# Stick-breaking attention: pre-summed decay terms of key blocks 1 to 3 for the first key block, with new rest buffers and semaphores, and changes on all four compute engines

A Trainium2 kernel in raw Bass, reviewed for correctness before it was run.

## The reference

~~~python
import jax, jax.numpy as jnp
from jax import lax
import numpy as np
D_MODEL = 1024
BATCH = 1
SEQ = 512
DEPTH = 2
ATT_HEAD_DIM = 64
ATT_DIM = D_MODEL // 2
ATT_HEADS = ATT_DIM // ATT_HEAD_DIM
Q_BLOCK = 128
CONV_DIM = D_MODEL // 2
CONV_WIDTH = 3
POOL_WINDOWS = (2, 4, 8, 16)
N_POOL_GROUPS = len(POOL_WINDOWS)
POOL_DIM = D_MODEL // 2
POOL_GROUP_DIM = POOL_DIM // N_POOL_GROUPS
N_BRANCHES = 3
BRANCH_DIM = D_MODEL // 2
IN_COLS = 3 * ATT_DIM + 3 * CONV_DIM + POOL_DIM + N_BRANCHES * D_MODEL
PEER_HEADS = 8
N_KEYS = 128
N_EXPERTS = N_KEYS * N_KEYS
PEER_QUERY_DIM = 256
PEER_HALF_DIM = PEER_QUERY_DIM // 2
PEER_TOPK = 16
PEER_TOKEN_CHUNK = 128
PLE_DIM = 256
RMS_EPS = 1e-6
kernel_name = "hybrid_stickbreak_conv_pool_peer"
def rmsnorm(x, g):
    xf = x.astype(jnp.float32)
    y = xf * lax.rsqrt(jnp.mean(xf * xf, axis=-1, keepdims=True) + RMS_EPS)
    return (y * g.astype(jnp.float32)).astype(x.dtype)
def stick_breaking_attention(q, k, v):
    b, h, s, dh = q.shape
    nb = s // Q_BLOCK
    scale = dh ** -0.5
    q_blocks = q.reshape(b, h, nb, Q_BLOCK, dh).transpose(2, 0, 1, 3, 4)
    k_pos = jnp.arange(s)
    def block(args):
        blk, q_blk = args
        q_pos = blk * Q_BLOCK + jnp.arange(Q_BLOCK)
        mask = k_pos[None, :] < q_pos[:, None]
        z = jnp.einsum('bhqd,bhkd->bhqk', q_blk, k).astype(jnp.float32) * scale
        log_beta = jax.nn.log_sigmoid(z)
        log_stay = jnp.where(mask, jax.nn.log_sigmoid(-z), 0.0)
        log_remain = lax.cumsum(log_stay, axis=3, reverse=True) - log_stay
        w = jnp.where(mask, jnp.exp(log_beta + log_remain), 0.0)
        return jnp.einsum('bhqk,bhkd->bhqd', w.astype(v.dtype), v)
    out = lax.map(block, (jnp.arange(nb), q_blocks))
    return out.transpose(1, 2, 0, 3, 4).reshape(b, h, s, dh)
def causal_short_conv(u, w):
    s = u.shape[1]
    up = jnp.pad(u, ((0, 0), (CONV_WIDTH - 1, 0), (0, 0)))
    return sum(w[j] * up[:, j:j + s] for j in range(CONV_WIDTH))
def causal_pool_mixer(u, pool_w):
    s = u.shape[1]
    pos = jnp.arange(s)
    outs = []
    for gi, win in enumerate(POOL_WINDOWS):
        ug = u[..., gi * POOL_GROUP_DIM:(gi + 1) * POOL_GROUP_DIM].astype(jnp.float32)
        cs = jnp.cumsum(ug, axis=1)
        shifted = jnp.pad(cs, ((0, 0), (win, 0), (0, 0)))[:, :s]
        count = jnp.minimum(pos + 1, win).astype(jnp.float32)
        pooled = (cs - shifted) / count[None, :, None] - ug
        outs.append(jnp.einsum('bsc,cd->bsd', pooled.astype(u.dtype), pool_w[gi]))
    return jnp.concatenate(outs, axis=-1)
def peer_ffn(xn, w_query, sub_keys, expert_u, expert_v):
    b, s, d = xn.shape
    q = jnp.einsum('bsd,dn->bsn', xn, w_query).reshape(b, s, PEER_HEADS, 2, PEER_HALF_DIM)
    scores = jnp.einsum('bshpc,hpkc->bshpk', q, sub_keys).astype(jnp.float32)
    half_vals, half_idx = lax.top_k(scores, PEER_TOPK)
    cand_vals = (half_vals[..., 0, :, None] + half_vals[..., 1, None, :]).reshape(
        b, s, PEER_HEADS, PEER_TOPK * PEER_TOPK)
    cand_idx = (half_idx[..., 0, :, None] * N_KEYS + half_idx[..., 1, None, :]).reshape(
        b, s, PEER_HEADS, PEER_TOPK * PEER_TOPK)
    top_vals, top_pos = lax.top_k(cand_vals, PEER_TOPK)
    expert_idx = jnp.take_along_axis(cand_idx, top_pos, axis=-1)
    gates = jax.nn.softmax(top_vals, axis=-1)
    n_chunks = (b * s) // PEER_TOKEN_CHUNK
    n_sel = PEER_HEADS * PEER_TOPK
    xc = xn.reshape(n_chunks, PEER_TOKEN_CHUNK, d)
    ic = expert_idx.reshape(n_chunks, PEER_TOKEN_CHUNK, n_sel)
    gc = gates.reshape(n_chunks, PEER_TOKEN_CHUNK, n_sel).astype(xn.dtype)
    def chunk(args):
        x_t, i_t, g_t = args
        u = jnp.take(expert_u, i_t, axis=0)
        act = jax.nn.gelu(jnp.einsum('ted,td->te', u, x_t)) * g_t
        return jnp.einsum('te,ted->td', act, jnp.take(expert_v, i_t, axis=0))
    return lax.map(chunk, (xc, ic, gc)).reshape(b, s, d)
def setup_inputs(seed: int = 0) -> dict:
    key = jax.random.key(seed)
    ks = jax.random.split(key, 20)
    def nrm(k, shape, scale):
        return jax.random.normal(k, shape, jnp.float32) * scale
    return {
        "x": nrm(ks[0], (BATCH, SEQ, D_MODEL), 1.0),
        "p": nrm(ks[1], (DEPTH, BATCH, SEQ, PLE_DIM), 1.0),
        "norm_mix": 1.0 + nrm(ks[2], (DEPTH, D_MODEL), 0.02),
        "w_in": nrm(ks[3], (DEPTH, D_MODEL, IN_COLS), D_MODEL ** -0.5),
        "q_norm": 1.0 + nrm(ks[4], (DEPTH, ATT_HEAD_DIM), 0.02),
        "k_norm": 1.0 + nrm(ks[5], (DEPTH, ATT_HEAD_DIM), 0.02),
        "conv_w": nrm(ks[6], (DEPTH, CONV_WIDTH, CONV_DIM), CONV_WIDTH ** -0.5),
        "pool_w": nrm(ks[7], (DEPTH, N_POOL_GROUPS, POOL_GROUP_DIM, POOL_GROUP_DIM), POOL_GROUP_DIM ** -0.5),
        "pool_scale": 1.0 + nrm(ks[8], (DEPTH, POOL_DIM), 0.02),
        "w_branch": nrm(ks[9], (DEPTH, N_BRANCHES, BRANCH_DIM, D_MODEL), BRANCH_DIM ** -0.5),
        "w_out": nrm(ks[10], (DEPTH, D_MODEL, D_MODEL), D_MODEL ** -0.5),
        "norm_ffn": 1.0 + nrm(ks[11], (DEPTH, D_MODEL), 0.02),
        "w_query": nrm(ks[12], (DEPTH, D_MODEL, PEER_HEADS * PEER_QUERY_DIM), D_MODEL ** -0.5),
        "sub_keys": nrm(ks[13], (DEPTH, PEER_HEADS, 2, N_KEYS, PEER_HALF_DIM), PEER_HALF_DIM ** -0.5),
        "expert_u": nrm(ks[14], (DEPTH, N_EXPERTS, D_MODEL), D_MODEL ** -0.5),
        "expert_v": nrm(ks[15], (DEPTH, N_EXPERTS, D_MODEL), PEER_HEADS ** -0.5),
        "norm_ple": 1.0 + nrm(ks[16], (DEPTH, D_MODEL), 0.02),
        "w_ple_gate": nrm(ks[17], (DEPTH, D_MODEL, D_MODEL), D_MODEL ** -0.5),
        "w_ple_proj": nrm(ks[18], (DEPTH, PLE_DIM, D_MODEL), PLE_DIM ** -0.5),
    }
def reference(x, p, norm_mix, w_in, q_norm, k_norm, conv_w, pool_w, pool_scale, w_branch,
              w_out, norm_ffn, w_query, sub_keys, expert_u, expert_v, norm_ple,
              w_ple_gate, w_ple_proj):
    b, s, _ = x.shape
    splits = np.cumsum([ATT_DIM, ATT_DIM, ATT_DIM, CONV_DIM, CONV_DIM, CONV_DIM, POOL_DIM])
    h = x
    for i in range(DEPTH):
        xn = rmsnorm(h, norm_mix[i])
        proj = jnp.einsum('bsd,dn->bsn', xn, w_in[i])
        q, k, v, cb, cc, cu, pu, gate_logits = jnp.split(proj, splits, axis=-1)
        def heads(t):
            return t.reshape(b, s, ATT_HEADS, ATT_HEAD_DIM).transpose(0, 2, 1, 3)
        qh = rmsnorm(heads(q), q_norm[i])
        kh = rmsnorm(heads(k), k_norm[i])
        att = stick_breaking_attention(qh, kh, heads(v))
        att = att.transpose(0, 2, 1, 3).reshape(b, s, ATT_DIM)
        conv = cb * causal_short_conv(cc * cu, conv_w[i])
        pool = causal_pool_mixer(pu, pool_w[i]) * pool_scale[i]
        branches = jnp.stack([att, conv, pool], axis=2)
        branch_d = jnp.einsum('bsjc,jcd->bsjd', branches, w_branch[i])
        gates = jax.nn.sigmoid(gate_logits.reshape(b, s, N_BRANCHES, D_MODEL))
        mixed = jnp.sum(gates * branch_d, axis=2)
        h = h + jnp.einsum('bsd,de->bse', mixed, w_out[i])
        h = h + peer_ffn(rmsnorm(h, norm_ffn[i]), w_query[i], sub_keys[i], expert_u[i], expert_v[i])
        ple_gate = jax.nn.sigmoid(jnp.einsum('bsd,de->bse', rmsnorm(h, norm_ple[i]), w_ple_gate[i]))
        h = h + ple_gate * jnp.einsum('bsr,rd->bsd', p[i], w_ple_proj[i])
    return h
_drawn_inputs = setup_inputs
def setup_inputs(seed=0):
    import zlib
    import numpy as np
    out = dict(_drawn_inputs(seed))
    spreads = {}
    factors = {'q_norm': 4.365, 'k_norm': 4.07, 'pool_scale': 2.696, 'norm_ple': 32.829}
    for name, (base, spread) in spreads.items():
        noise = np.random.default_rng([zlib.crc32(name.encode()), seed]).standard_normal(out[name].shape)
        drawn = base * np.exp(spread * noise) if base else spread * noise
        out[name] = __import__('jax').numpy.asarray(drawn.astype(out[name].dtype))
    for name, factor in factors.items():
        out[name] = (out[name] * factor).astype(out[name].dtype)
    return out
~~~

## The kernel before

This version passed the check below.

Parts that the change does not touch are left out, as marked.

~~~python
import concourse.bass as bass
from concourse import mybir
from contextlib import ExitStack, contextmanager
P = 128
D, SEQ, DEPTH = 1024, 512, 2
DC = D // P
DH, SCALE_ROOT = 64, 8.0
NBLK = SEQ // P
PAIRS = 4
GROUPS = 4
NB = 3
HP, NK, TOPK = 16, 128, 16
PH = HP // 2
SLOTS = PH * TOPK
EPS = 1e-6
RING, RAW, AHEAD = 8, 4, 4
EG = 4
NG = NK // EG
MT = 3
M = MT * P
N_MIX = 0
N_GATE = N_MIX + 8 * PAIRS
N_BR = N_GATE + NB * DC
N_OUT = N_BR + NB * DC // 2
N_QRY = N_OUT + DC
N_U = N_QRY + HP
N_V = N_U + NK
N_PT = N_V + NK
N_PLE = N_PT + 4
T = N_PLE + DC
assert T % RING == 0 and N_U % RING == 4 and N_V % RING == 4
EARLY = 15
LAST_E = 2 * (EARLY - 1)
X_ODD = N_U + EARLY * EG
X_END = X_ODD + 12 * (EARLY - 1)
assert X_END + 7 * EG == N_PT and NG == 2 * EARLY + 2
TURNS = ((12, 8), (12, 19), (9, 29))
HOT_E, POOL_E, LAST_T = 36, 124, 116
EXP_TAIL = 110
V_MIX = 0
V_BR = V_MIX + 8 * PAIRS
V_OUT = V_BR + NB * DC
V_QRY = V_OUT + DC
V_ADD = V_QRY + HP
V_ALL = V_ADD + DC
X_READ = (NB + 2) * (DC - 1)
A_U = NB * DC
EARLY_PJ = 4
A_PLE = A_U + NK
A_ALL = A_PLE + DC
assert V_ALL % 4 == 0
C_GAIN = 0
C_QG = C_GAIN + DEPTH * 3 * DC
C_KG = C_QG + DEPTH
C_CW = C_KG + DEPTH
C_PS = C_CW + DEPTH * GROUPS * 3
C_WIN = C_PS + DEPTH * GROUPS
C_CNT = C_WIN + GROUPS
C_EPS = C_CNT + GROUPS * 16
C_QEPS = C_EPS + 1
NVEC = C_QEPS + 1
TB = 32
NTB = M // TB
QUADS = M // 4
HOT_END = HOT_E + QUADS * 2 // 3
HOT_PARTS = ((HOT_E, (EARLY * EG - HOT_E) // 8), (EARLY * EG, (HOT_END - EARLY * EG) // 8))
assert TB // 4 == DC and HOT_END < EXP_TAIL < LAST_T and (POOL_E - AHEAD) % 8 == 0
def quads_at(e):
    k = (e - HOT_E) % 8
    first = (e - HOT_E) // 8 * 12 + k // 2 * 3 + k % 2 * 2
    return range(first, first + 2 - k % 2)
DVE_LAYER, DVE_PAIR, DVE_TURN = 205, 12, 2
LOWEST = -3.0e38
class Steps:
    def __init__(self, eng, sem, passed):
        self.eng, self.sem, self.base, self.k, self.passed = eng, sem, 0, 0, passed
    def link(self, ins, apart=False):
        self.k += 1
        ins.then_inc(self.sem, 1)
        self.eng.wait_ge(self.sem, self.base + self.k)
        if apart:
            self.eng.sem_inc(self.passed, 1)
    @contextmanager
    def loop(self, trips, per, start=0):
        base, k = self.base, self.k
        with self.eng.Fori(start, start + trips) as i:
            self.base, self.k = i * per + (base + k - start * per), 0
            yield i
            assert self.k == per, f"steps in this loop: {self.k}"
        self.base, self.k = base, k + trips * per
def trunk_kernel(nc, xT, stream, keys, vec, out):
    f32, f32r, u32 = mybir.dt.float32, mybir.dt.float32r, mybir.dt.uint32
    ALU, ACT, AX = mybir.AluOpType, mybir.ActivationFunctionType, mybir.AxisListType
    gate_table = nc.dram_tensor("gate_table", (NTB, P, NK * TB), f32, kind="Internal").ap()
    early = nc.dram_tensor("early", (P, NK, SEQ), f32, kind="Internal").ap()
# ... lines 96 to 103 left out
    KB = 1024
# ... lines 105 to 124 left out
    brh = sb("brh", o_x, [P, 2, GROUPS, SEQ], f32r)
    brl = sb("brl", o_x + 16 * KB, [P, 2, GROUPS, SEQ], f32r)
    sq = sb("sq", o_t + 39 * KB, [P, 2, SEQ])
    sqs = sb("sqs", o_t + 36 * KB, [P, SEQ])
    rs = [sb("rs_mix", o_t + 29 * KB // 2, [P, SEQ]), sb("rs_ffn", o_t + 36 * KB + 512, [P, SEQ]), sb("rs_ple", o_t + 8 * KB, [P, SEQ])]
    rs2 = sb("rs2", o_t + 12800, [P, SEQ])
    rsT = sb("rsT", o_c + 3776, [P, NBLK])
    xn = [sb(f"xn{c}", o, [P, SEQ]) for c, o in enumerate(
        [o_r + 24 * KB + 2 * KB * c for c in range(4)] + [o_t + 32 * KB, o_t + 34 * KB, o_t + 39 * KB, o_t + 41 * KB])]
    def packed(name, off, dt=f32):
        return [sb(f"{name}{s}", off + 4 * sum(SEQ - z * P for z in range(s)), [P, SEQ - s * P], dt) for s in range(NBLK)]
    attS = [packed(f"attS{h}_", o_r + 5 * KB * h) for h in range(2)]
    attSl = [packed(f"attSl{h}_", o_r + 5 * KB * h, f32r) for h in range(2)]
    attW = [packed(f"attW{h}_", o_r + 5 * KB * h) for h in range(2)]
    attSh = [packed(f"attSh{h}_", o_r + (10 + 5 * h) * KB, f32r) for h in range(2)]
    vT = sb("vT", o_t + 33 * KB // 2, [P, SEQ])
    qrs = sb("qrs", o_r + 20 * KB, [P, SEQ])
    ksq = sb("ksq", o_r + 22 * KB, [P, SEQ])
    qb = sb("qb", o_r + 24 * KB, [P, SEQ])
    kb = sb("kb", o_r + 26 * KB, [P, SEQ])
    vb = sb("vb", o_r + 28 * KB, [P, NBLK, P])
    ccb = sb("ccb", o_r + 30 * KB, [P, SEQ])
    uc = sb("uc", o_t, [P, 2 + SEQ])
    pw = sb("pw", o_t + 2112, [P, 5, 16 + SEQ])
    pfirst = sb("pfirst", o_t + 2112 + 10560, [P, 16])
    pv = sb("pv", o_r + 20 * KB, [P, SEQ])
    ph = sb("ph", o_r + 24 * KB, [P, SEQ], f32r)
    pl = sb("pl", o_r + 22 * KB, [P, SEQ], f32r)
    BR = sb("BR", o_b, [P, NB, GROUPS, SEQ])
    G3 = sb("G3", o_r, [P, NB, DC, SEQ])
    mh = sb("mh", o_r + 16 * KB, [P, DC, SEQ], f32r)
# ... lines 156 to 160 left out
    SC = sb("SC", o_t, [P, NBLK, HP, NK])
# ... lines 162 to 179 left out
    LB = sb("LB", o_r + 24 * KB, [P, 2, 4, 2, NK], f32r)
# ... lines 181 to 201 left out
    with ctx:
        banks = ctx.enter_context(nc.psum_tensor("banks", [P, 8, SEQ], f32))
# ... lines 204 to 208 left out
        def sem(name):
            return ctx.enter_context(nc.semaphore(name))
# ... lines 211 to 222 left out
        const_ready = sem("const_ready")
        passed = sem("passed")
        sq_ready, sq_used, root_ready = sem("sq_ready"), sem("sq_used"), sem("root_ready")
        xn_ready, xh_ready, xl_ready, x_read = sem("xn_ready"), sem("xh_ready"), sem("xl_ready"), sem("x_read")
        rs_ready, rs_turned = sem("rs_ready"), sem("rs_turned")
        gate_scaled, ple_scaled, pj_out = sem("gate_scaled"), sem("ple_scaled"), sem("pj_out")
        ple_added = sem("ple_added")
        scale_ready, square_ready = sem("scale_ready"), sem("square_ready")
        qk_sq, qk_ssq, qk_root, qk_ready = sem("qk_sq"), sem("qk_ssq"), sem("qk_root"), sem("qk_ready")
        v_turned, v_ready = sem("v_turned"), sem("v_ready")
        def two(name):
            return [sem(f"{name}{h}") for h in range(2)]
        z_ready, abs_ready, ln_ready, sp_ready = two("z_ready"), two("abs_ready"), two("ln_ready"), two("sp_ready")
        sp_masked, arg_ready, w_ready, w_masked = two("sp_masked"), two("arg_ready"), two("w_ready"), two("w_masked")
        sp_hi, sp_lo, signs_ready = two("sp_hi"), two("sp_lo"), sem("signs_ready")
        pv_ready, pv_taken = sem("pv_ready"), sem("pv_taken")
        pooled, pooled_hi, pooled_lo = sem("pooled"), sem("pooled_hi"), sem("pooled_lo")
        br_hi, br_lo, mix_ready, mix_hi, mix_lo = sem("br_hi"), sem("br_lo"), sem("mix_ready"), sem("mix_hi"), sem("mix_lo")
        sc_high = sem("sc_high")
        keys_hi, keys_lo, qh_ready, scores_out, sc_ready = sem("keys_hi"), sem("keys_lo"), sem("qh_ready"), sem("scores_out"), sem("sc_ready")
        top_ready, ex_ready, slots_ready, turned, tabs_ready = sem("top_ready"), sem("ex_ready"), sem("slots_ready"), sem("turned"), sem("tabs_ready")
        found_ready = sem("found_ready")
        hot_ready, hot_added, gates_low = sem("hot_ready"), sem("hot_added"), sem("gates_low")
        hot_used = sem("hot_used")
        staged = sem("staged")
        table_out = [sem("table_out0"), sem("table_out1")]
        gate_in = [sem("gate_in0"), sem("gate_in1")]
        early_in, early_out = [sem("early_in0"), sem("early_in1")], [sem("early_out0"), sem("early_out1")]
        a_ready, ah_ready, al_ready = sem("a_ready"), sem("ah_ready"), sem("al_ready")
        exp_ready, dve_step, pool_step = two("exp_ready"), sem("dve_step"), sem("pool_step")
        block = ctx.enter_context(nc.Block())
        def score_bank(k):
            return 6 if k == HP - 2 else 4 - k % 2 * 2
        def late_bank(m):
            return bank[(1, 0, 7, 3)[m - EARLY_PJ]]
# ... lines 258 to 291 left out
        def _(pool):
# ... lines 293 to 304 left out
            pool.affine_select(out=negtri[:, :], in_=negones[:, :], compare_op=ALU.is_ge, fill=0.0,
                               base=0, pattern=[[-1, P]], channel_multiplier=1).then_inc(const_ready, 1)
            def keep_later(buf, sb_, done):
                d = buf[sb_][:, 0:P]
                pool.affine_select(out=d, in_=d, compare_op=ALU.is_gt, fill=0.0,
                                   base=0, pattern=[[1, P]], channel_multiplier=-1).then_inc(done, 1)
            def gather_squares(o):
                pool.wait_ge(sq_ready, o * DC + 2)
                pool.tensor_tensor(sqs[:, :], sq[:, 0, :], sq[:, 1, :], ALU.add).then_inc(sq_used, 2)
                for c in range(2, DC - 1):
                    pool.wait_ge(sq_ready, o * DC + c + 1)
                    pool.wait_ge(sq_used, 2 + o * DC + c)
                    pool.tensor_tensor(sqs[:, :], sqs[:, :], sq[:, c % 2, :], ALU.add).then_inc(sq_used, 1)
            gather_squares(0)
            with pool.Fori(0, DEPTH) as l:
                with pool.Fori(0, PAIRS) as b:
                    a = l * (4 * PAIRS) + b * 4
                    for h in range(2):
                        for i, s in enumerate(reversed(range(NBLK))):
                            pool.wait_ge(sp_ready[h], a + i + 1)
                            apart(pool)
                            keep_later(attS[h], s, sp_masked[h])
                    for h in range(2):
                        for i, s in enumerate(reversed(range(NBLK))):
                            pool.wait_ge(w_ready[h], a + i + 1)
                            apart(pool)
                            keep_later(attW[h], s, w_masked[h])
                gather_squares(l * 3 + 1)
                def split(k, i=0):
                    n = l * T + i * 8 + k
                    pool.wait_ge(hi_split, n + 1)
                    pool.tensor_tensor(lo[k % RING][:, :], raw[k % RAW][:, :], hi[k % RING][:, :].bitcast(f32),
                                       ALU.subtract).then_inc(lo_split, 1)
                pool.wait_ge(lo_split, RAW + l * T + N_U + AHEAD)
                apart(pool)
                with pool.Fori(0, (POOL_E - AHEAD) // 8) as c:
                    for k in range(8):
# ... lines 342 to 367 left out
        def _(act):
# ... lines 369 to 375 left out
            def split(l, k, i=0):
# ... lines 377 to 379 left out
                act.wait_ge(tile_done, n + 1)
                act.activation(hi[k % RING][:, 0:w], raw[k % RAW][:, 0:w], ACT.Copy).then_inc(hi_split, 1)
            def square(l, k, c):
                if k == 0:
# ... lines 384 to 390 left out
            def round_h(l, k, c):
                gain = vt[:, bass.ds(l * (3 * DC) + C_GAIN + k * DC + c, 1)]
                act.activation(xh[:, c, :], hT[:, c, :], ACT.Copy, scale=gain).then_inc(xh_ready, 1)
            def root(l, k):
                act.wait_ge(sq_used, 2 + (l * 3 + k) * DC + DC)
# ... lines 396 to 409 left out
            act.wait_ge(const_ready, 1)
            act.activation(tri_r[:, :], negtri[:, :], ACT.Copy).then_inc(signs_ready, 1)
            act.activation(ones_r[:, :], negones[:, :], ACT.Copy).then_inc(signs_ready, 1)
            with act.Fori(0, DEPTH) as l:
                root(l, 0)
                act.wait_ge(scale_ready, l + 1)
                act.activation(rs2[:, :], rs[0][:, :], ACT.Square).then_inc(square_ready, 1)
                with act.Fori(0, PAIRS) as b:
# ... lines 418 to 431 left out
                    split(l, 6, b)
                    a = l * (4 * PAIRS) + b * 4
                    def decay(h):
                        for i, s in enumerate(in_turn):
                            act.wait_ge(abs_ready[h], a + i + 1)
                            act.activation(attS[h][s][:, :], attS[h][s][:, :], ACT.Exp, scale=-1.0)\
                               .then_inc(exp_ready[h], 1)
                    def logs(h):
                        for i, s in enumerate(reversed(range(NBLK))):
                            act.wait_ge(exp_ready[h], a + (1, 3, 3, 4)[i])
                            act.activation(attS[h][s][:, :], attS[h][s][:, :], ACT.Ln, bias=1.0)\
                               .then_inc(ln_ready[h], 1)
                    def high_sums(h):
                        for i, s in enumerate(reversed(range(NBLK))):
                            act.wait_ge(sp_masked[h], a + i + 1)
                            act.activation(attSh[h][s][:, :], attS[h][s][:, :], ACT.Copy).then_inc(sp_hi[h], 1)
                    def weights(h):
                        act.wait_ge(arg_ready[h], l * PAIRS + b + 1)
                        for s in reversed(range(NBLK)):
                            act.activation(attW[h][s][:, :], att[h][s], ACT.Exp).then_inc(w_ready[h], 1)
                    decay(0)
                    logs(0)
                    decay(1)
                    high_sums(0)
                    logs(1)
                    high_sums(1)
                    split(l, 7, b)
                    weights(0)
                    split(l, 8, b)
                    weights(1)
                    act.wait_ge(pooled, l * PAIRS + b + 1)
                    act.activation(ph[:, :], pv[:, :], ACT.Copy).then_inc(pooled_hi, 1)
                    split(l, 9, b)
                    split(l, 10, b)
# ... lines 466 to 479 left out
                for c in range(GROUPS):
                    act.wait_ge(x_read, l * X_READ + (NB - 1) * (DC - 1) + c + 1)
                    act.activation(brh[:, 0, c, :], BR[:, 0, c, :], ACT.Copy).then_inc(br_hi, 1)
                squash(NB - 1, DC - 1)
                split(l, N_GATE + DC - 1 + AHEAD, NB - 1)
                for j in range(NB):
# ... lines 486 to 489 left out
                    for c in range(GROUPS if j else 0):
                        act.activation(brh[:, j % 2, c, :], BR[:, j, c, :], ACT.Copy).then_inc(br_hi, 1)
                    if j > 0:
                        for k in range(DC // 2):
                            split(l, N_BR + (j - 1) * (DC // 2) + k + AHEAD)
                for m in range(DC):
                    if m % 2 == 0:
                        split(l, N_BR + DC + m // 2 + AHEAD)
                    act.wait_ge(mix_ready, l * DC + m + 1)
                    act.activation(mh[:, m, :], G3[:, 0, m, :], ACT.Copy).then_inc(mix_hi, 1)
                for m in range(DC):
                    split(l, N_OUT + m + AHEAD)
# ... lines 502 to 507 left out
                act.wait_ge(keys_in, l * 16 + 16)
                act.activation(keyhl[:, :, 0, :], keyraw[:, :, :], ACT.Copy).then_inc(keys_hi, 1)
                def take_scores(l, k):
                    act.wait_ge(scores_out, l * HP + k + 1)
# ... lines 512 to 515 left out
                def round_xn(c):
                    act.wait_ge(xn_ready, l * DC + c + 1)
                    if c < DC - 1:
                        act.wait_ge(x_read, l * X_READ + NB * (DC - 1) + c + 1)
                    act.activation(xh[:, c, :], xn[c][:, :], ACT.Copy).then_inc(xh_ready, 1)
                for k in range(HP):
                    if k == HP - 1:
                        for c in range(DC - 2):
                            round_xn(c)
                    act.wait_ge(tile_done, RING + l * T + N_QRY + k + 1)
                    act.activation(qh[:, k % 2, :], bank[k % 2][:, :], ACT.Copy).then_inc(qh_ready, 1)
                    if k == HP - 1:
                        round_xn(DC - 2)
# ... lines 529 to 550 left out
                def exponents(c):
                    act.wait_ge(top_ready, l * NBLK + c + 1)
                    act.activation(ex[:, :, :], ex[:, :, :], ACT.Exp, scale=rsT[:, c:c + 1]).then_inc(ex_ready, 1)
                for e in range(HOT_E):
# ... lines 555 to 584 left out
                def high(g, u):
                    act.wait_ge(a_ready, l * NG + g + 1)
                    act.activation(ah[:, u, :, :], af[:, :, :], ACT.Copy).then_inc(ah_ready, 1)
                for e in range(LAST_T, NK):
                    dense_gelu(N_U + e, e)
# ... lines 590 to 599 left out
                apart(act)
                def period(i, z, prep=True, ahead=True):
                    k0 = N_V + z * EG + AHEAD
                    split(l, k0, i)
# ... lines 604 to 618 left out
                for m in range(MT):
                    act.activation(vout[:, m, 0:SEQ], bank[m * 2][:, :], ACT.Copy).then_inc(vout_left, 1)
                def take_pj(m):
                    act.wait_ge(v_out, l * EARLY_PJ + m + 1)
                    act.activation(pj[:, m, :], bank[6 + m % 2][:, :], ACT.Copy).then_inc(pj_out, 1)
                def added(c):
                    act.wait_ge(dve_evac, 4 + l * V_ALL + V_ADD + c + 1)
# ... lines 626 to 669 left out
        def _(dve):
# ... lines 671 to 680 left out
            def split(l, k, i=0):
# ... lines 682 to 684 left out
                dve.tensor_tensor(lo[k % RING][:, 0:w], raw[k % RAW][:, 0:w],
                                  hi[k % RING][:, 0:w].bitcast(f32), ALU.subtract).then_inc(lo_split, 1)
            def inverse(l, k):
                dve.wait_ge(root_ready, l * 3 + k + 1)
                ins = dve.reciprocal(rs[k][:, :], rs[k][:, :])
                link(ins)
            def low_h(l, k, c, n):
                gain = vt[:, bass.ds(l * (3 * DC) + C_GAIN + k * DC + c, 1)]
                dve.wait_ge(xh_ready, n + c + 1)
                dve.scalar_tensor_tensor(xl[:, c, :], hT[:, c, :], gain, xh[:, c, :].bitcast(f32),
                                         ALU.mult, ALU.subtract).then_inc(xl_ready, 1)
            dve.wait_ge(vec_in, 16)
            dve.wait_ge(const_ready, 1)
# ... lines 698 to 705 left out
            with steps.loop(DEPTH, DVE_LAYER) as l:
# ... lines 707 to 710 left out
                with steps.loop(PAIRS, DVE_PAIR) as b:
# ... lines 712 to 719 left out
                    dve.tensor_tensor(kb[:, :], bank[1][:, :], rs[0][:, :], ALU.mult).then_inc(dve_evac, 1)
                    dve.wait_ge(qk_root, s1 * 2 + 1)
                    link(dve.reciprocal(qrs[:, :], qrs[:, :]))
                    dve.scalar_tensor_tensor(qb[:, :], qb[:, :], vt[:, bass.ds(l + C_QG, 1)], qrs[:, :],
                                             ALU.mult, ALU.mult).then_inc(qk_ready, 1)
                    dve.wait_ge(tile_done, n0 + 3)
                    dve.tensor_tensor(vT[:, :], bank[4][:, :], rs[0][:, :], ALU.mult).then_inc(dve_evac, 1)
                    dve.wait_ge(qk_root, s1 * 2 + 2)
                    link(dve.reciprocal(ksq[:, :], ksq[:, :]))
                    dve.scalar_tensor_tensor(kb[:, :], kb[:, :], vt[:, bass.ds(l + C_KG, 1)], ksq[:, :],
                                             ALU.mult, ALU.mult).then_inc(qk_ready, 1)
                    split(l, 5, b)
                    a = s1 * 4
                    def magnitudes(h):
                        for n, s in zip((2, 2, 3, 4), in_turn):
                            dve.wait_ge(z_ready[h], a + n)
                            dve.tensor_scalar(attS[h][s][:, :].bitcast(u32), att[h][s].bitcast(u32),
                                              0x7FFFFFFF, None, ALU.bitwise_and).then_inc(abs_ready[h], 1)
                    def softplus(h):
                        for i, s in enumerate(reversed(range(NBLK))):
                            dve.wait_ge(ln_ready[h], a + i + 1)
                            dve.scalar_tensor_tensor(attS[h][s][:, :], att[h][s], 0.0,
                                                     attS[h][s][:, :], ALU.max, ALU.add).then_inc(sp_ready[h], 1)
                    def low_sums(h):
                        for i, s in enumerate(reversed(range(NBLK))):
                            dve.wait_ge(sp_hi[h], a + i + 1)
                            dve.tensor_tensor(attSl[h][s][:, :], attS[h][s][:, :],
                                              attSh[h][s][:, :].bitcast(f32), ALU.subtract).then_inc(sp_lo[h], 1)
                    def pool_tokens():
                        taken(4)
                        for w in range(GROUPS):
                            link(dve.tensor_tensor(pw[:, w + 1, 16:], pw[:, w, 16:], pw[:, w, 16 - (1 << w):16 + SEQ - (1 << w)],
                                                   ALU.add))
                        total = pw[:, bass.ds(b + 1, 1), :].rearrange("p a t -> p (a t)")
                        link(dve.scalar_tensor_tensor(pv[:, :], total[:, 16:], vt[:, bass.ds(b + C_WIN, 1)], pw[:, 0, 16:],
                                                      ALU.mult, ALU.subtract))
                        link(dve.tensor_tensor(pfirst[:, :], total[:, 16:32], vt[:, bass.ds(b * 16 + C_CNT, 16)], ALU.mult))
                        dve.tensor_tensor(pv[:, 0:16], pfirst[:, :], pw[:, 0, 16:32], ALU.subtract).then_inc(pooled, 1)
                    magnitudes(0)
                    magnitudes(1)
                    dve.wait_ge(tile_done, n0 + 4)
                    dve.tensor_tensor(pw[:, 0, 16:], bank[0][:, :], rs[0][:, :], ALU.mult).then_inc(dve_evac, 1)
                    softplus(0)
                    low_sums(0)
                    split(l, 6, b)
                    dve.wait_ge(tile_done, n0 + 5)
                    dve.wait_ge(square_ready, l + 1)
                    dve.tensor_tensor(ccb[:, :], bank[1][:, :], rs2[:, :], ALU.mult).then_inc(dve_evac, 1)
                    softplus(1)
                    low_sums(1)
                    split(l, 7, b)
                    pool_tokens()
                    dve.wait_ge(v_turned, s1 + 1)
                    dve.tensor_copy(vb[:, :, :].rearrange("p s c -> p (s c)"), bank[2][:, :]).then_inc(v_ready, 1)
                    split(l, 8, b)
                    dve.wait_ge(pooled_hi, s1 + 1)
                    dve.tensor_tensor(pl[:, :], pv[:, :], ph[:, :].bitcast(f32), ALU.subtract).then_inc(pooled_lo, 1)
                    taken(5)
                    dve.wait_ge(tile_done, n0 + 6)
                    dve.tensor_tensor(uc[:, 2:2 + SEQ], bank[0][:, :], ccb[:, :], ALU.mult).then_inc(dve_evac, 1)
                    taken(6)
                    y = BR[:, 1, bass.ds(b, 1), :].rearrange("p a t -> p (a t)")
                    def tap(j):
                        return vt[:, bass.ds(l * (GROUPS * 3) + b * 3 + (C_CW + j), 1)]
                    link(dve.tensor_scalar(y, uc[:, 0:SEQ], tap(0), None, ALU.mult))
                    split(l, 9, b)
                    for j in range(1, 3):
                        link(dve.scalar_tensor_tensor(y, uc[:, j:j + SEQ], tap(j), y, ALU.mult, ALU.add))
                    link(dve.tensor_tensor(y, y, rs[0][:, :], ALU.mult))
                    dve.wait_ge(tile_done, n0 + 7)
                    dve.tensor_tensor(y, bank[1][:, :], y, ALU.mult).then_inc(dve_evac, 1)
                    dve.wait_ge(pv_ready, s1 + 1)
                    dve.tensor_copy(BR[:, 0, bass.ds(b, 1), :].rearrange("p a t -> p (a t)"), bank[2][:, :])\
                       .then_inc(pv_taken, 1)
# ... lines 794 to 811 left out
                def mixed_low(m):
                    dve.wait_ge(mix_hi, l * DC + m + 1)
                    dve.tensor_tensor(ml[:, m, :], G3[:, 0, m, :], mh[:, m, :].bitcast(f32), ALU.subtract).then_inc(mix_lo, 1)
                for m in range(DC - 1):
                    scale_gate(NB - 1, m)
# ... lines 817 to 821 left out
                for j in range(NB):
                    for m in range(DC):
# ... lines 824 to 835 left out
                        if j:
# ... lines 837 to 840 left out
                            else:
                                add.then_inc(mix_ready, 1)
                                if m:
                                    mixed_low(m - 1)
                mixed_low(DC - 1)
                for m in range(DC):
                    dve.wait_ge(tile_done, RING + l * T + N_OUT + m + 1)
                    dve.tensor_tensor(hT[:, m, :], hT[:, m, :], bank[m % 2][:, :], ALU.add).then_inc(dve_evac, 1)
                    if m < DC - 1:
                        split(l, N_OUT + m + AHEAD)
                    low_h(l, 1, m, l * (4 * DC) + DC)
                split(l, N_OUT + DC - 1 + AHEAD)
                dve.wait_ge(keys_hi, l + 1)
                dve.tensor_tensor(keyhl[:, :, 1, :], keyraw[:, :, :], keyhl[:, :, 0, :].bitcast(f32), ALU.subtract).then_inc(keys_lo, 1)
                def low_xn(c):
                    dve.wait_ge(xh_ready, l * (4 * DC) + 2 * DC + c + 1)
                    dve.tensor_tensor(xl[:, c, :], xn[c][:, :], xh[:, c, :].bitcast(f32), ALU.subtract).then_inc(xl_ready, 1)
                def take_scores(k):
                    dve.wait_ge(sc_high, l * HP + k + 1)
# ... lines 860 to 895 left out
                def select(c):
# ... lines 897 to 926 left out
                    for z, eq in ((0, eqi), (1, eqj)):
# ... lines 928 to 931 left out
                        link(dve.tensor_reduce(slot3[:, z, :, :], eq[:, :, :, :], AX.X, ALU.add))
                    dve.wait_ge(ex_ready, l * NBLK + c + 1)
                    link(dve.tensor_reduce(ssum[:, 0, :], ex[:, :, :], AX.X, ALU.add))
                    link(dve.reciprocal(ssum[:, 1, :], ssum[:, 0, :]))
# ... lines 936 to 947 left out
                def one_hots(n):
# ... lines 949 to 951 left out
                    dve.tensor_tensor(found[:, u, :, :, :], iota[:, :].unsqueeze(1).unsqueeze(1).to_broadcast(two),
                                      tabs[:, 0:2, cut].unsqueeze(3).to_broadcast(two), ALU.is_equal).then_inc(found_ready, 1)
                    if n >= 2:
                        add_low(n - 2)
# ... lines 956 to 960 left out
                def add_low(n):
                    t, q = n // DC, n % DC
                    dve.wait_ge(staged, l * QUADS + (n + 1))
                    cells = stage[t % 2][:, :, q * 4:q * 4 + 4]
                    dve.tensor_tensor(cells, cells, hot_pair[n % 2][:, 0], ALU.add).then_inc(hot_added, 1)
                for n in range(QUADS):
                    one_hots(n)
# ... lines 968 to 998 left out
                def begin(g, u, turn):
                    dve.wait_ge(al_ready, l * NG + g)
                    gated(g, u, turn)
                def period(i, z, prep=True, opens=False, taken=False):
                    k0 = N_V + z * EG + AHEAD
                    g = i * 2 + z + 1
# ... lines 1005 to 1018 left out
                    for r in range(4):
# ... lines 1020 to 1023 left out
                        dve.scalar_tensor_tensor(acc[:, :], vrow[r][:, :], aval[:, z, r:r + 1], acc[:, :],
                                                 ALU.mult, ALU.add).then_inc(axpy_done, 1)
                        if not opens and not taken:
                            split(l, k0 + r, i)
# ... lines 1028 to 1050 left out
                def add_values(c):
                    dve.wait_ge(turned_back, l * DC + c + 1)
                    dve.tensor_tensor(hT[:, c, :], hT[:, c, :], bank[2 * c % 6 + c // 3 % 2][:, :], ALU.add).then_inc(dve_evac, 1)
                def low_value(c):
                    low_h(l, 2, c, l * (4 * DC) + 3 * DC)
# ... lines 1056 to 1077 left out
                for m in range(DC):
# ... lines 1079 to 1087 left out
                    link(dve.tensor_tensor(pj[:, m, :], pj[:, m, :] if m < EARLY_PJ else late_bank(m)[:, :], ge[:, m % 2, :], ALU.mult))
                    dve.tensor_tensor(hT[:, m, :], hT[:, m, :], pj[:, m, :], ALU.add).then_inc(ple_added, 1)
                    if m < DC - 2:
                        split(l, N_PLE + m + AHEAD)
# ... lines 1092 to 1096 left out
        def _(pe):
# ... lines 1098 to 1101 left out
            def three(out_ap, w, mov_h, mov_l, first, last):
# ... lines 1103 to 1105 left out
                return ins
            def dense(l, k, out_ap, mov, i=0, after=None, half=None, late=None, signal=False):
                if half != 1:
                    pe.wait_ge(lo_split, RAW + l * T + i * 8 + k + 1)
# ... lines 1110 to 1119 left out
            def last_sums(o):
# ... lines 1121 to 1123 left out
                pe.matmul(bank[6][:, :], ones[:, :], sq[:, 1, :], start=False, stop=True,
                          skip_group_check=True).then_inc(sq_used, 1)
            with pe.Fori(0, DEPTH) as l:
                def pair(b, first):
                    s1 = l * PAIRS + b
                    v0 = l * V_ALL + b * 8
                    def taken(n):
                        pe.wait_ge(dve_evac, v0 + 4 + n)
                    def mix(k, to, half=None):
                        opening = first and k == 0
                        dense(l, k, bank[to][:, :], (xh, xl), b, (xl_ready, l * (4 * DC)) if opening else None, half,
                              late=l * 3 if opening else None)
                    def ssq(z):
                        pe.wait_ge(qk_sq, s1 * 2 + z + 1)
                        pe.matmul(bank[2 + z][:, :], headones[:, :], ksq[:, :], start=True, stop=True).then_inc(qk_ssq, 1)
                    def score(h, s, opens):
                        r = h * DH
                        pe.matmul(att[h][s], kb[r:r + DH, s * P:(s + 1) * P], qb[r:r + DH, s * P:SEQ],
                                  start=opens, stop=True, skip_group_check=True).then_inc(z_ready[h], 1)
                    def remain(h):
                        for i, s in enumerate(reversed(range(NBLK))):
                            pe.wait_ge(sp_lo[h], s1 * 4 + i + 1)
                            for j in range(s, NBLK):
                                for part in (attSh, attSl):
                                    ins = pe.matmul(att[h][s][:, (j - s) * P:], (tri_r if j == s else ones_r)[:, :],
                                                    part[h][j][:, :], start=False, stop=True, skip_group_check=True)
                        ins.then_inc(arg_ready[h], 1)
                    def weigh_both():
                        for h in range(2):
                            pe.wait_ge(w_masked[h], s1 * 4 + 4)
                        for s in range(NBLK):
                            for h in range(2):
                                r = h * DH
                                ins = pe.matmul(bank[2][r:r + DH, s * P:SEQ], vb[:, s, r:r + DH], attW[h][s][:, :],
                                                start=s == 0, stop=s == NBLK - 1, skip_group_check=True)
                        return ins
                    taken(-2)
                    mix(0, 0)
                    taken(0)
                    mix(1, 1)
                    pe.wait_ge(pv_taken, s1 + 1)
                    if not first:
                        ssq(0)
# ... lines 1167 to 1175 left out
                    taken(3)
                    pe.wait_ge(qk_ready, s1 * 2 + 2)
                    for s in in_turn:
                        for h in range(2):
# ... lines 1180 to 1184 left out
                    remain(1)
                    pe.wait_ge(w_ready[0], s1 * 4 + 4)
                    for s in range(NBLK):
                        ins = pe.transpose(bank[2][:, s * P:(s + 1) * P], vT[:, s * P:(s + 1) * P], ident[:, :])
                    ins.then_inc(v_turned, 1)
                    taken(5)
                    mix(6, 1)
                    pe.wait_ge(v_ready, s1 + 1)
                    weigh_both().then_inc(pv_ready, 1)
                    pe.wait_ge(pooled_lo, s1 + 1)
                    pe.wait_ge(lo_split, RAW + l * T + b * 8 + 8)
                    three(bank[3][:, :], (7, 0), ph[:, :], pl[:, :], True, True).then_inc(tile_done, 1)
                pair(0, True)
                with pe.Fori(1, PAIRS) as b:
# ... lines 1199 to 1203 left out
                for j in range(NB):
                    for m in range(DC):
# ... lines 1206 to 1209 left out
                        for c in range(GROUPS):
                            if m == 0:
                                pe.wait_ge(br_lo, (l * NB + j) * GROUPS + c + 1)
                            ins = three(bank[m % 2][:, :], (k % RING, (m % 2 * GROUPS + c) * P), brh[:, j % 2, c, :],
                                        brl[:, j % 2, c, :], c == 0, c == GROUPS - 1)
                        ins.then_inc(tile_done if m % 2 else half_out, 1)
                for m in range(DC):
                    pe.wait_ge(dve_evac, 4 + l * V_ALL + V_OUT + m - 1)
# ... lines 1218 to 1282 left out
                experts(LAST_T, NK - LAST_T)
                def values(i, z, first=False, last=False):
                    pe.wait_ge(al_ready, l * NG + i * 2 + z + 1)
                    for k in range(EG):
# ... lines 1287 to 1384 left out
def kernel(**inputs):
# ... lines 1386 to 1407 left out
    aps = [nc.dram_tensor(f"in_{k}", v.shape, mybir.dt.from_np(v.dtype), kind="ExternalInput").ap() for k, v in ins.items()]
    out = nc.dram_tensor("out_0", (P, DC, SEQ), mybir.dt.float32, kind="ExternalOutput").ap()
# ... lines 1410 to 1414 left out
~~~

## The change

For key block 0, the suffix sum over later blocks took separate all-ones matmuls for blocks 1, 2 and 3, each in a high and a low part. The change adds the three masked softplus blocks element by element into `rest[h]`, splits that sum into `resth` and `restl`, and applies the all-ones matrix once per part. This moves work off TensorE onto a few short Pool, VectorE and ScalarE instructions. The new buffers reuse the 6 KiB that `qrs`, `ksq` and `qb` occupy, which are idle by then.

~~~diff
--- before.py
+++ after.py
@@ -68,9 +68,9 @@
 def quads_at(e):
     k = (e - HOT_E) % 8
     first = (e - HOT_E) // 8 * 12 + k // 2 * 3 + k % 2 * 2
     return range(first, first + 2 - k % 2)
-DVE_LAYER, DVE_PAIR, DVE_TURN = 205, 12, 2
+DVE_LAYER, DVE_PAIR, DVE_TURN = 213, 14, 2
 LOWEST = -3.0e38
 class Steps:
     def __init__(self, eng, sem, passed):
         self.eng, self.sem, self.base, self.k, self.passed = eng, sem, 0, 0, passed
@@ -136,8 +136,11 @@
     attS = [packed(f"attS{h}_", o_r + 5 * KB * h) for h in range(2)]
     attSl = [packed(f"attSl{h}_", o_r + 5 * KB * h, f32r) for h in range(2)]
     attW = [packed(f"attW{h}_", o_r + 5 * KB * h) for h in range(2)]
     attSh = [packed(f"attSh{h}_", o_r + (10 + 5 * h) * KB, f32r) for h in range(2)]
+    rest = [sb(f"rest{h}", o_r + 20 * KB + 3 * KB * h, [P, 3 * P]) for h in range(2)]
+    restl = [sb(f"restl{h}", o_r + 20 * KB + 3 * KB * h, [P, 3 * P], f32r) for h in range(2)]
+    resth = [sb(f"resth{h}", o_r + 43 * KB // 2 + 3 * KB * h, [P, 3 * P], f32r) for h in range(2)]
     vT = sb("vT", o_t + 33 * KB // 2, [P, SEQ])
     qrs = sb("qrs", o_r + 20 * KB, [P, SEQ])
     ksq = sb("ksq", o_r + 22 * KB, [P, SEQ])
     qb = sb("qb", o_r + 24 * KB, [P, SEQ])
@@ -234,8 +237,9 @@
             return [sem(f"{name}{h}") for h in range(2)]
         z_ready, abs_ready, ln_ready, sp_ready = two("z_ready"), two("abs_ready"), two("ln_ready"), two("sp_ready")
         sp_masked, arg_ready, w_ready, w_masked = two("sp_masked"), two("arg_ready"), two("w_ready"), two("w_masked")
         sp_hi, sp_lo, signs_ready = two("sp_hi"), two("sp_lo"), sem("signs_ready")
+        rest_begun, rest_ready, rest_hi, rest_lo = two("rest_begun"), two("rest_ready"), two("rest_hi"), two("rest_lo")
         pv_ready, pv_taken = sem("pv_ready"), sem("pv_taken")
         pooled, pooled_hi, pooled_lo = sem("pooled"), sem("pooled_hi"), sem("pooled_lo")
         br_hi, br_lo, mix_ready, mix_hi, mix_lo = sem("br_hi"), sem("br_lo"), sem("mix_ready"), sem("mix_hi"), sem("mix_lo")
         sc_high = sem("sc_high")
@@ -322,8 +326,11 @@
                     for h in range(2):
                         for i, s in enumerate(reversed(range(NBLK))):
                             pool.wait_ge(sp_ready[h], a + i + 1)
                             apart(pool)
+                            if s == 1:
+                                pool.affine_select(out=rest[h][:, 0:P], in_=attS[h][s][:, 0:P], compare_op=ALU.is_gt, fill=0.0,
+                                                   base=0, pattern=[[1, P]], channel_multiplier=-1).then_inc(rest_begun[h], 1)
                             keep_later(attS[h], s, sp_masked[h])
                     for h in range(2):
                         for i, s in enumerate(reversed(range(NBLK))):
                             pool.wait_ge(w_ready[h], a + i + 1)
@@ -444,8 +451,11 @@
                     def high_sums(h):
                         for i, s in enumerate(reversed(range(NBLK))):
                             act.wait_ge(sp_masked[h], a + i + 1)
                             act.activation(attSh[h][s][:, :], attS[h][s][:, :], ACT.Copy).then_inc(sp_hi[h], 1)
+                        act.wait_ge(rest_begun[h], l * PAIRS + b + 1)
+                        act.wait_ge(rest_ready[h], l * PAIRS + b + 1)
+                        act.activation(resth[h][:, :], rest[h][:, :], ACT.Copy).then_inc(rest_hi[h], 1)
                     def weights(h):
                         act.wait_ge(arg_ready[h], l * PAIRS + b + 1)
                         for s in reversed(range(NBLK)):
                             act.activation(attW[h][s][:, :], att[h][s], ACT.Exp).then_inc(w_ready[h], 1)
@@ -739,19 +749,28 @@
                         for i, s in enumerate(reversed(range(NBLK))):
                             dve.wait_ge(ln_ready[h], a + i + 1)
                             dve.scalar_tensor_tensor(attS[h][s][:, :], att[h][s], 0.0,
                                                      attS[h][s][:, :], ALU.max, ALU.add).then_inc(sp_ready[h], 1)
+                    def add_rests(h):
+                        dve.wait_ge(sp_masked[h], a + 2)
+                        link(dve.tensor_tensor(rest[h][:, P:], attS[h][1][:, P:], attS[h][2][:, :], ALU.add))
+                        dve.tensor_tensor(rest[h][:, 2 * P:], rest[h][:, 2 * P:], attS[h][3][:, :], ALU.add)\
+                           .then_inc(rest_ready[h], 1)
                     def low_sums(h):
                         for i, s in enumerate(reversed(range(NBLK))):
                             dve.wait_ge(sp_hi[h], a + i + 1)
                             dve.tensor_tensor(attSl[h][s][:, :], attS[h][s][:, :],
                                               attSh[h][s][:, :].bitcast(f32), ALU.subtract).then_inc(sp_lo[h], 1)
+                        dve.wait_ge(rest_hi[h], s1 + 1)
+                        dve.tensor_tensor(restl[h][:, :], rest[h][:, :], resth[h][:, :].bitcast(f32),
+                                          ALU.subtract).then_inc(rest_lo[h], 1)
                     def pool_tokens():
                         taken(4)
                         for w in range(GROUPS):
                             link(dve.tensor_tensor(pw[:, w + 1, 16:], pw[:, w, 16:], pw[:, w, 16 - (1 << w):16 + SEQ - (1 << w)],
                                                    ALU.add))
                         total = pw[:, bass.ds(b + 1, 1), :].rearrange("p a t -> p (a t)")
+                        dve.wait_ge(arg_ready[0], s1 + 1)
                         link(dve.scalar_tensor_tensor(pv[:, :], total[:, 16:], vt[:, bass.ds(b + C_WIN, 1)], pw[:, 0, 16:],
                                                       ALU.mult, ALU.subtract))
                         link(dve.tensor_tensor(pfirst[:, :], total[:, 16:32], vt[:, bass.ds(b * 16 + C_CNT, 16)], ALU.mult))
                         dve.tensor_tensor(pv[:, 0:16], pfirst[:, :], pw[:, 0, 16:32], ALU.subtract).then_inc(pooled, 1)
@@ -759,14 +778,16 @@
                     magnitudes(1)
                     dve.wait_ge(tile_done, n0 + 4)
                     dve.tensor_tensor(pw[:, 0, 16:], bank[0][:, :], rs[0][:, :], ALU.mult).then_inc(dve_evac, 1)
                     softplus(0)
+                    add_rests(0)
                     low_sums(0)
                     split(l, 6, b)
                     dve.wait_ge(tile_done, n0 + 5)
                     dve.wait_ge(square_ready, l + 1)
                     dve.tensor_tensor(ccb[:, :], bank[1][:, :], rs2[:, :], ALU.mult).then_inc(dve_evac, 1)
                     softplus(1)
+                    add_rests(1)
                     low_sums(1)
                     split(l, 7, b)
                     pool_tokens()
                     dve.wait_ge(v_turned, s1 + 1)
@@ -1142,12 +1163,16 @@
                                   start=opens, stop=True, skip_group_check=True).then_inc(z_ready[h], 1)
                     def remain(h):
                         for i, s in enumerate(reversed(range(NBLK))):
                             pe.wait_ge(sp_lo[h], s1 * 4 + i + 1)
-                            for j in range(s, NBLK):
+                            for j in range(s, NBLK if s else 1):
                                 for part in (attSh, attSl):
                                     ins = pe.matmul(att[h][s][:, (j - s) * P:], (tri_r if j == s else ones_r)[:, :],
                                                     part[h][j][:, :], start=False, stop=True, skip_group_check=True)
+                        pe.wait_ge(rest_lo[h], s1 + 1)
+                        for part in (resth, restl):
+                            ins = pe.matmul(att[h][0][:, P:], ones_r[:, :], part[h][:, :], start=False, stop=True,
+                                            skip_group_check=True)
                         ins.then_inc(arg_ready[h], 1)
                     def weigh_both():
                         for h in range(2):
                             pe.wait_ge(w_masked[h], s1 * 4 + 4)
~~~

## The check

The check is the build for the chip, then a run in the instruction-level simulator with its race detector on. The run must end, and the outputs must be finite and agree with the reference within bounds. The ways it can end:

A. it passes
B. a data race: two accesses to the same memory (SBUF, PSUM or DRAM) that nothing orders, a PSUM bank conflict among them
C. a semaphore race: a wait that different increments can meet, or an increment or clear that is not ordered with a wait and can change what the wait sees
D. deadlock or hang: instructions wait on each other for ever, whether the build finds the cycle, the simulator stops, or the run times out
E. NaN or inf turns up in an output or on the way
F. wrong values: finite, but they differ from the reference by more than the check allows
G. a read of memory that was never written or still holds another tile's data, or an access out of bounds
H. the build refuses the kernel: no space, an operand or instruction that the hardware rules do not allow, or a check of the builder such as low-precision accumulation
I. the chip stops the program with an error

## The review, before the run

**Layout.** `rest0` is at 20–21.5 KB of `o_r`, `resth0` at 21.5–23, `rest1` at 23–24.5 and `resth1` at 24.5–26. Together they cover `qrs`, `ksq` and `qb` exactly and stop where `kb` starts.

**Old contents.** `magnitudes(0)` and `magnitudes(1)` wait for `z_ready[h]` up to `a + 4` before any softplus. Every score matmul has therefore read `qb`, and `qk_ready` has covered the reads of `qrs` and `ksq`, before `sp_ready` or `rest_ready` lets anyone write here. Safe.

**Later contents.**
- `pv` (20–22 KB) overwrites `rest0` and part of `resth0`. The new `dve.wait_ge(arg_ready[0], s1 + 1)` covers that.
- `ph` (24–26 KB) is written by ScalarE after `weights(1)` has waited for `arg_ready[1]`.
- `pl` (22–24 KB) waits for `pooled_hi`, which follows the same ScalarE wait. Safe.

**Deadlock.**
- `high_sums(0)` needs `rest_ready[0]`, which VectorE gives before `low_sums(0)`. It also needs `rest_begun[0]`, which Pool gives after `sp_ready[0]` reaches `a + 3`.
- `remain(0)` needs only VectorE work that precedes `pool_tokens`, so the new `arg_ready[0]` wait closes no cycle in the code shown.

**Counts.** `add_rests` has one `link` and runs twice per pair: 12 + 2 = 14, and 205 + 4·2 = 213. Each new semaphore gets one increment per pair and head, against waits of `s1 + 1`.

**Arithmetic and shapes.**
- `rest[:, 0:P]` is the masked diagonal of block 1.
- `rest[:, P:]` is 256 columns of block 1 plus block 2, and `rest[:, 2 * P:]` adds the 128 columns of block 3. The query columns line up with `att[h][0][:, P:]`, 384 wide.
- `range(s, NBLK if s else 1)` keeps only the triangular term for block 0.
- The high/low split matches the existing one, so accuracy should hold.

**Pool.** The copy into `rest` reads the diagonal before `keep_later` rewrites it in place. This is a same-engine write after read, and each core works through its own partitions in order. It is probably accepted.

**The doubtful place: the opening wait of `add_rests`.** Softplus runs s = 3, 2, 1, 0, so its completions are `sp_ready[h]` = `a+1`, `a+2`, `a+3`, `a+4`. Pool masks in the same order.

`dve.wait_ge(sp_masked[h], a + 2)` therefore proves that blocks 3 and 2 are written and masked. The next instruction reads `attS[h][1][:, P:]`, the output of the third softplus, whose completion is `a + 3`. Pool never touches those columns, but VectorE wrote them two instructions earlier, and nothing it has waited for shows that write finished. The fourth softplus waits only for `ln_ready`, which does not depend on it either.

The Trainium skill's Vector engine page says the drain between operations does not make a same-engine read after write safe, though it also reports that one intervening operation hid the stale read on silicon. A detector that orders accesses by semaphores need not credit that.

The rest of this kernel does not rely on distance. `pool_tokens` calls `taken(4)`, apparently for VectorE's own earlier `pw` write, many instructions later. `taken(5)` and `taken(6)` do the same for `ccb` and `uc`. Many adjacent dependencies shown go through `link`, including the one inside `add_rests`. Waiting for `a + 3` would have ordered this read through `sp_ready`.

A weaker point is that the second addition reads `attS[h][3]`, and the first `low_sums` instruction overwrites those bytes after only `sp_hi[h]` at `a + 1`. In-order reads make this write after read likely harmless.

The values should come out right in execution, so any failure should be the detector's report rather than a numerical mismatch. The least trusted line is `dve.wait_ge(sp_masked[h], a + 2)`.

Chances: A 26%, B 65%, C 2%, D 2%, E 1%, F 2%, G 1%, H 1%, I 0%.

Forecast: B.

## The result

The version failed with a data race.

~~~text
RaceCondition: Single-core race (core 0)
READ(attS0_1_101) without proper synchronization with prior op WRITE(attS0_1_101) which is DVE instruction #37, but this READ is only synchronized with DVE instructions through #36.
Prior Instruction I-6598 : DVE TensorScalarPtr wait:S[ln_ready0]>=R[DVE_tmp_6571] out=[dt.float32@attS0_1_101_set:[[384, 128], [1, 384]]] in=[dt.float32@banks_set+3072:[[4096, 128], [1, 384]], 0, dt.float32@attS0_1_101_set:[[384, 128], [1, 384]]] op0=AluOpType.max reverse0=False op1=AluOpType.add reverse1=False apply_transpose=False is_tensor_scalar_addr=False is_scalar_tensor_tensor=True is_tensor_tensor_scan=False negate_second_output=False  update:S[sp_ready0]++1
Current Instruction I-6602 : DVE TensorTensor wait:S[sp_masked0]>=R[DVE_tmp_6565] out=[dt.float32@rest0_132_set+128:[[384, 128], [1, 256]]] in=[dt.float32@attS0_1_101_set+128:[[384, 128], [1, 256]], dt.float32@attS0_2_102_set:[[256, 128], [1, 256]]] op=AluOpType.add  update:S[dve_step]++1
~~~

## The repair

A later version passed the same check. Against the failing version:

~~~diff
--- before.py
+++ after.py
@@ -745,19 +745,19 @@
                             dve.wait_ge(z_ready[h], a + n)
                             dve.tensor_scalar(attS[h][s][:, :].bitcast(u32), att[h][s].bitcast(u32),
                                               0x7FFFFFFF, None, ALU.bitwise_and).then_inc(abs_ready[h], 1)
                     def softplus(h):
                         for i, s in enumerate(reversed(range(NBLK))):
                             dve.wait_ge(ln_ready[h], a + i + 1)
                             dve.scalar_tensor_tensor(attS[h][s][:, :], att[h][s], 0.0,
                                                      attS[h][s][:, :], ALU.max, ALU.add).then_inc(sp_ready[h], 1)
                     def add_rests(h):
-                        dve.wait_ge(sp_masked[h], a + 2)
+                        dve.wait_ge(sp_masked[h], a + 3)
                         link(dve.tensor_tensor(rest[h][:, P:], attS[h][1][:, P:], attS[h][2][:, :], ALU.add))
                         dve.tensor_tensor(rest[h][:, 2 * P:], rest[h][:, 2 * P:], attS[h][3][:, :], ALU.add)\
                            .then_inc(rest_ready[h], 1)
                     def low_sums(h):
                         for i, s in enumerate(reversed(range(NBLK))):
                             dve.wait_ge(sp_hi[h], a + i + 1)
                             dve.tensor_tensor(attSl[h][s][:, :], attS[h][s][:, :],
                                               attSh[h][s][:, :].bitcast(f32), ALU.subtract).then_inc(sp_lo[h], 1)
                         dve.wait_ge(rest_hi[h], s1 + 1)
~~~

## Why

**The lines.** `softplus(h)` runs over `reversed(range(NBLK))`, so it writes the blocks in the order s = 3, 2, 1, 0. Its completions take `sp_ready[h]` to `a+1`, `a+2`, `a+3` and `a+4`. Block 1 is the third write, which belongs to `a+3`.

Pool walks the blocks in the same order. Before each one it does `pool.wait_ge(sp_ready[h], a + i + 1)`, and afterwards `keep_later` raises `sp_masked[h]`. When `sp_masked[h]` reaches `a+n`, the first n softplus writes have therefore finished.

`add_rests(h)` opened with `dve.wait_ge(sp_masked[h], a + 2)`. That proves blocks 3 and 2. The next instruction reads two things:
- `attS[h][2][:, :]`, the second write, which is covered;
- `attS[h][1][:, P:]`, the third write, which is not covered.

It reads nothing of block 3; within `add_rests` the following addition does that.

Being later in the same VectorE queue does not count as completion. The fourth softplus stands between the write and the read, and it waits only for `ln_ready[h]`. That wait says nothing about the third softplus having finished.

**The message.** The prior instruction is the softplus on `attS0_1`, 384 columns wide, which updates `sp_ready0`. The current one writes `rest0` at offset 128 from `attS0_1` at offset 128 and from `attS0_2`, and waits on `sp_masked0`. The write is VectorE instruction #37 and the read is synchronised through #36. Block 2's softplus directly precedes block 1's in the loop, so #36 fits the second softplus. The wait for `a + 2` reaches exactly that far.

The version before had no such gap. `low_sums` was the next VectorE reader of block 1, and it waits for `sp_hi[h]` at `a+3`. ScalarE gives that only after `sp_masked[h]` at `a+3`.

**The repair.** The one changed line is `dve.wait_ge(sp_masked[h], a + 3)`. Pool can raise that third increment only after `pool.wait_ge(sp_ready[h], a + 3)`, which needs the third softplus to have completed. The read is now ordered by the chain VectorE to Pool to VectorE. This cures the fault: the instruction that reads block 1 cannot start before the write of block 1 is known to be done. The function serves both heads, so head 1 is repaired too, although the tool reported only head 0.

The `link` on the first addition, the `rest_begun` and `rest_ready` waits, the new `arg_ready[0]` wait in `pool_tokens`, the buffer overlaps, the step totals 14 and 213 and the changed matmul ranges have nothing to do with this fault. All stayed as they were in the version that passed.

Adding a wait for `sp_ready[h]` at `a + 3` would appear to order the same read (not run). The wait for `sp_masked[h]` at `a + 2` would have to stay beside it, because the additions also read the columns of blocks 3 and 2 that Pool masks.

**Not settled.** The report is a single pair of accesses from a run that failed on it. No run shows what values the failing version would have produced had it continued.

## On a chip

Probably only the checker objects here: the Trainium skill's page on the Vector engine reports stale reads between consecutive Vector operations with no semaphore, but also that one intervening Vector operation removed them, and the fourth softplus stands between this write and this read. Nothing in the failing code guarantees the order, however, and no chip run is shown.

## The review in hindsight

The review was right in both letter and place. The deciding step was to write out the reversed block order beside the semaphore values: it listed "`sp_ready[h]` = `a+1`, `a+2`, `a+3`, `a+4`" and then asked which value belongs to each operand of the first addition. That gave block 1 at `a + 3` against a wait for `a + 2`.

It also noted the point that makes the gap easy to overlook. Pool masks only columns 0 to P, so the columns from P onward look as if they need nothing from Pool, while their writer on VectorE still has to be proved finished. It refused to take the intervening softplus as synchronisation, and the tool's "through #36" bears that out.

It named the later repair exactly: "Waiting for `a + 3` would have ordered this read through `sp_ready`." Its weaker suspicion, that `low_sums` overwrites block 3 after the second addition's read, was weighed as harmless. The repaired version passed with that pair of lines unchanged.

## What to carry to other kernels

When a new instruction reads several blocks that one compute engine finishes in the order of a loop, write down the completion count that each block carries, and check that the wait reaches the largest count among those read, especially where the loop runs in reverse. This holds for blocks the same engine wrote: here the race detector did not accept program order or an instruction in between as proof that a write had finished. A wait on another engine's semaphore covers one's own earlier writes only up to the count which that engine had itself, directly or through other engines, waited for before the increment.
